# A change to a kernel

A Trainium2 kernel in raw Bass. Each change is traced through the code before it is run; then its result is given, and at the end why.

## The inputs

From the reference program:

~~~python
D_MODEL = 1024
BATCH = 1
SEQ = 512
DEPTH = 1
DEC_BATCH = 8
DEC_SEQ = 8
PAST_LEN = 4096
PAGE_SIZE = 128
D_MIX = D_MODEL
D_ATTN = D_MIX // 2
D_SSM = D_MIX - D_ATTN
HEAD_DIM = 64
N_HEADS = D_ATTN // HEAD_DIM
N_KV_HEADS = N_HEADS
ATTN_SCALE = HEAD_DIM ** -0.5
Q_BLOCK = 128
FORGET_BIAS_INIT = 3.0
SSM_GROUP = 16
N_SSM_GROUPS = D_SSM // SSM_GROUP
SSM_STATE = 64
DT_MIN = 1e-3
DT_MAX = 1e-1
N_EXPERTS = 64
TOP_K = 8
D_EXPERT = 256
D_SHARED = 256
ROUTE_SCALE = 2.5
ROUTER_BIAS_SCALE = 0.01
MOE_BLOCK = 128
RMS_EPS = 1e-6
IN_SPLITS = (D_ATTN, 2 * D_ATTN, 3 * D_ATTN, 3 * D_ATTN + N_HEADS)
D_IN = 3 * D_ATTN + N_HEADS + D_SSM
kernel_name = 'hymba_fox_s5_moe_step'
~~~

The reference program's inputs, by name, type and shape:

~~~text
x_prompt: float32 [1, 512, 1024]
x_sample: float32 [8, 8, 1024]
cache_k: float32 [1, 320, 128, 8, 64]
cache_v: float32 [1, 320, 128, 8, 64]
cache_logf: float32 [1, 320, 128, 8]
page_table: int32 [8, 32]
state_ssm_re: float32 [1, 8, 32, 64]
state_ssm_im: float32 [1, 8, 32, 64]
norm_mix_w: float32 [1, 1024]
w_in: float32 [1, 1024, 2056]
b_forget: float32 [1, 8]
q_norm_w: float32 [1, 64]
k_norm_w: float32 [1, 64]
lambda_re: float32 [1, 32, 64]
lambda_im: float32 [1, 32, 64]
log_dt: float32 [1, 32]
b_re: float32 [1, 32, 64, 16]
b_im: float32 [1, 32, 64, 16]
c_re: float32 [1, 32, 16, 64]
c_im: float32 [1, 32, 16, 64]
d_skip: float32 [1, 512]
w_glu: float32 [1, 512, 512]
b_glu: float32 [1, 512]
attn_out_norm_w: float32 [1, 512]
ssm_out_norm_w: float32 [1, 512]
w_out: float32 [1, 1024, 1024]
norm_ffn_w: float32 [1, 1024]
w_router: float32 [1, 1024, 64]
router_bias: float32 [1, 64]
w_gate_e: float32 [1, 64, 1024, 256]
w_up_e: float32 [1, 64, 1024, 256]
w_down_e: float32 [1, 64, 256, 1024]
w_gate_s: float32 [1, 1024, 256]
w_up_s: float32 [1, 1024, 256]
w_down_s: float32 [1, 256, 1024]
~~~

## The kernel

This version passes the check below. Parts that the changes do not touch are left out, as marked.

~~~python
import concourse.bass as bass
from concourse import mybir
from contextlib import ExitStack
import numpy as np
F32 = mybir.dt.float32
I32 = mybir.dt.int32
BF16 = mybir.dt.bfloat16
ALU = mybir.AluOpType
ACT = mybir.ActivationFunctionType
AX = mybir.AxisListType
P = 128
D = 1024
SEQ = 512
DEC_B, DEC_S = 8, 8
T_S = DEC_B * DEC_S
T = SEQ + T_S
PT = SEQ // P
TT = PT + 1
KD = D // P
# ... lines 20 to 23 left out
KA = DA // P
# ... lines 25 to 32 left out
NE = 64
TOPK = 8
# ... lines 35 to 44 left out
def rows(t):
    return P if t < PT else T_S
# ... lines 47 to 53 left out
    sb = nc.alloc_sbuf_tensor
# ... lines 55 to 78 left out
def project(nc, a, o, m):
    sb, sem = nc.alloc_sbuf_tensor, m.sem
# ... lines 81 to 84 left out
    m.uT = sb("uT", [P, KS, T], F32)
    m.mixT = sb("mixT", [P, KA + KS, T], F32)
# ... lines 87 to 113 left out
    with (
        nc.sbuf_tensor("x_in", [P, TT, D], F32) as x_in,
        nc.sbuf_tensor("vec_rows", [32, P], F32) as vec_rows,
        nc.sbuf_tensor("w_in", [P, KD, D_IN], F32) as w_in,
# ... lines 118 to 126 left out
        nc.sbuf_tensor("after", [P, 2, NH], F32) as after,
# ... lines 128 to 133 left out
    ):
        x_loaded = [sem(f"x_loaded{t}") for t in range(TT)]
        vec_loaded, bc_loaded = sem("vec_loaded"), sem("bc_loaded")
        w_loaded = [sem(f"w_in_loaded{k}") for k in range(KD)]
# ... lines 138 to 149 left out
        spare = m.mixT[:, :, :].rearrange("p a n -> p (a n)")
# ... lines 151 to 153 left out
        with nc.Block(no_gpsimd_drain=True) as block:
            @block.sync
            def _(sp):
# ... lines 157 to 160 left out
                def x_rows(t):
                    src = a["x_prompt"][0, t * P:(t + 1) * P, :] if t < PT else a["x_sample"].rearrange("b s d -> (b s) d")
                    sp.dma_start(x_in[0:rows(t), t, :], src).then_inc(x_loaded[t], 16)
# ... lines 164 to 206 left out
                for c in range(KS):
                    sp.wait_ge(u_done, 2 * c + 2)
                    sp.dma_start(m.u_scr[c * P:(c + 1) * P, :], m.uT[:, c, :]).then_inc(stored, 16)
# ... lines 210 to 282 left out
            def _(pool):
# ... lines 284 to 292 left out
                pool.sem_inc(after_ready, 1)
# ... lines 294 to 311 left out
            def _(dve):
# ... lines 313 to 331 left out
                def normed(t):
                    n = rows(t)
                    dve.wait_ge(sumsq_done, t + 1)
                    dve.tensor_scalar(stat[0:n, 1, t:t + 1], stat[0:n, 0, t:t + 1], 1.0 / D, EPS, ALU.mult, ALU.add).then_inc(ms_done, 1)
# ... lines 336 to 412 left out
            def _(pe):
# ... lines 414 to 489 left out
                for c in range(KS):
# ... lines 491 to 496 left out
                    over_width(pu[:, 1, 0:T_S], P, w, lambda k: xT[:, k, SEQ:T]).then_inc(u_mm, 1)
# ... lines 498 to 517 left out
ENG = mybir.EngineType
GB = 4
N_GB = NG // GB
def mixers(nc, a, o, m):
    sem = m.sem
# ... lines 523 to 552 left out
    m.w_gu = ring[:, :].rearrange("p (s g k n) -> p s g k n", g=2, k=KD, n=DE)
# ... lines 554 to 556 left out
    with ExitStack() as scope:
        sb = lambda *args: scope.enter_context(nc.sbuf_tensor(*args))
        ps = lambda *args: scope.enter_context(nc.psum_tensor(*args))
        flat = lambda x: x[:, :, :].rearrange("p a n -> p (a n)")
# ... lines 561 to 618 left out
        late = flat(m.mixT)[:, KA * T:]
# ... lines 620 to 663 left out
        def pages(sp, cache, place, arrived, n):
            ids = nc.values_load_multi_w_load_instructions(m.page_row[0:1, n * GRP:(n + 1) * GRP], engines=(ENG.SP,), min_val=0, max_val=N_POOL - 1,
                                                         skip_runtime_bounds_check_because="a page table holds numbers of pages of the pool")[1]
            for i in range(GRP):
                sp.dma_start(place[:, i * DA:(i + 1) * DA], cache[0, bass.ds(ids[i], 1)].rearrange("n k h d -> (n k) (h d)")).then_inc(arrived, 16)
# ... lines 669 to 674 left out
        with nc.Block(no_gpsimd_drain=True) as block:
            @block.sync
            def _(sp):
# ... lines 678 to 720 left out
                for i in range(2):
# ... lines 722 to 724 left out
                    sp.dma_start(m.w_out[:, ks, :], a["w_out"][0, i * D // 2:(i + 1) * D // 2].rearrange("(k p) n -> p k n", p=P)).then_inc(w_out_in[i], 16)
# ... lines 726 to 735 left out
            def _(pool):
# ... lines 737 to 741 left out
                pool.sem_inc(q_zero, 1)
# ... lines 743 to 746 left out
                pool.sem_inc(sgn_done, 1)
# ... lines 748 to 750 left out
                pool.sem_inc(pT_zero, 1)
# ... lines 752 to 755 left out
                pool.sem_inc(parts_done, 1)
# ... lines 757 to 762 left out
                pool.sem_inc(heads_done, 1)
                pool.sem_inc(consts_c, 1)
                def turns_of(part, spare):
# ... lines 766 to 786 left out
                    pool.sem_inc(tab_done, 1)
# ... lines 788 to 792 left out
                pool.sem_inc(h_zero, 1)
# ... lines 794 to 978 left out
            def _(dve):
# ... lines 980 to 987 left out
                def past_maximum(p):
                    b, g = divmod(p, PPS)
                    dve.wait_ge(sc_mm, p + 1)
                    dve.tensor_reduce(g_max[:, p:p + 1], ps_sc[:, :], AX.X, ALU.max)
# ... lines 992 to 1004 left out
                def weights_scaled(i):
                    dve.wait_ge(w_out_in[i], 16)
                    for k in range(i * KD // 2, (i + 1) * KD // 2):
# ... lines 1008 to 1025 left out
                def sample_placed(b):
                    dve.wait_ge(oTs_mm, b + 1)
                    oT = ps_pT[:, 0:2 * DEC_S * HP].rearrange("p (a e q) -> p a e q", a=HP, e=2)
                    for e in range(2):
                        rs = slice(e * HD, e * HD + HD)
                        last = dve.tensor_copy(m.mixT[rs, 0:HP, SEQ + b * DEC_S:SEQ + (b + 1) * DEC_S], oT[rs, :, e, :])
                    last.then_inc(oTs_taken, 1)
                def maximum(u):
# ... lines 1034 to 1038 left out
                    dve.tensor_reduce(stat[:, 0:1], ps_s[:, 0:n], AX.X, ALU.max)
# ... lines 1040 to 1053 left out
                def placed(v):
                    i, t, h, n = parts_of(2 * v)
                    dve.wait_ge(oT_mm, v + 1)
                    dve.tensor_copy(m.mixT[:, i, t * P:(t + 1) * P], ps_o[:, 128:256]).then_inc(oT_done, 1)
                def steps():
# ... lines 1059 to 1063 left out
                    dve.tensor_scalar(turns_i[:, :], W(2), float(1 / (2 * np.pi)), None, ALU.mult)
# ... lines 1065 to 1080 left out
                def doubled():
# ... lines 1082 to 1086 left out
                    tt(W(7), W(9), W(10), ALU.subtract)
# ... lines 1088 to 1099 left out
                def factors():
# ... lines 1101 to 1103 left out
                    dve.tensor_scalar(W(7), W(6), 1.0, None, ALU.subtract)
# ... lines 1105 to 1115 left out
                    tt(W(11), W(11), W(12), ALU.subtract)
# ... lines 1117 to 1129 left out
                def power(j):
# ... lines 1131 to 1135 left out
                    tt(re(j), W(12), W(13), ALU.subtract)
                    tt(im(j), W(14), W(15), ALU.add)
                    dve.drain()
                def last_powers():
# ... lines 1140 to 1143 left out
                    dve.sem_inc(consts_done, 1)
# ... lines 1145 to 1150 left out
                def inputs_added():
                    dve.drain()
                    tt(bbar[:, 0], bbar[:, 0], b_tmp[:, 0], ALU.add)
                    tt(bbar[:, 1], bbar[:, 1], b_tmp[:, 1], ALU.subtract)
                    dve.drain()
                    dve.sem_inc(consts_done, 1)
                r0, r1, r2, r3 = (rot[:, i, :, :] for i in range(4))
                of_block = lambda b: slice(b * GB, (b + 1) * GB)
                def rotated(b):
# ... lines 1160 to 1169 left out
                    tt(r2, C, e1, ALU.mult)
                    tt(r3, S, e0, ALU.mult).then_inc(rot_done, 1)
                    dve.drain()
                    tt(r0, r0, r1, ALU.subtract)
                    tt(r2, r2, r3, ALU.add)
                def scanned(b):
                    dve.drain()
                    for g in range(GB):
                        at = b * GB + g
                        for src, dst in ((r0, r1), (r2, r3)):
                            dve.tensor_tensor_scan(dst[:, g, :], decay[:, at:at + 1].to_broadcast((P, NC_P)), src[:, g, :], 0.0, ALU.mult, ALU.add)
                def turned_back(b):
# ... lines 1182 to 1185 left out
                    tt(r2, S, r3, ALU.mult)
# ... lines 1187 to 1190 left out
                    tt(h_blk[:, b % 2, :, 1:NC_P], r0[:, :, 0:NC_P - 1], r2[:, :, 0:NC_P - 1], ALU.add)
                    tt(h_last[:, gs], r0[:, :, NC_P - 1], r2[:, :, NC_P - 1], ALU.add).then_inc(states_done, 1)
                def skip(k):
                    dve.wait_ge(y_back[k], 16)
                    dve.scalar_tensor_tensor(z[:, k, :].rearrange("p (n s) -> p s n", s=L), m.uT[:, k, :].rearrange("p (s n) -> p s n", s=L),
# ... lines 1196 to 1200 left out
                q_new = m.qT[:, :, SEQ:T].rearrange("p a (b i) -> p b a i", i=DEC_S)
# ... lines 1202 to 1212 left out
                dve.tensor_reduce(g_max[:, N_PAIR:N_PAIR + DEC_B], ps_pT[:, 0:T_S].rearrange("p (b t) -> p b t", b=DEC_B), AX.X, ALU.max)
# ... lines 1214 to 1216 left out
                dve.tensor_reduce(second[:, 0:HP], ident[:, :, 1, :], AX.X, ALU.add)
# ... lines 1218 to 1221 left out
                dve.tensor_reduce(second[:, 4:5], second[:, 0:HP], AX.X, ALU.add)
# ... lines 1223 to 1235 left out
                for turn in range(TURNS):
# ... lines 1237 to 1247 left out
                    if at_stream(turn, 1) is not None:
# ... lines 1249 to 1253 left out
                    if at_stream(turn, 0) is not None:
                        streams_back(at_stream(turn, 0))
                    if at_stream(turn, 2) is not None:
# ... lines 1257 to 1285 left out
                    if block_of(turn, 2) is not None:
                        rotated(block_of(turn, 2))
                    if block_of(turn, 3) is not None:
                        scanned(block_of(turn, 3))
                    if block_of(turn, 4) is not None:
                        turned_back(block_of(turn, 4))
                    if skip_of(turn) is not None:
# ... lines 1293 to 1297 left out
            def _(pe):
# ... lines 1299 to 1478 left out
                for turn in range(TURNS):
# ... lines 1480 to 1491 left out
                    if at_stream(turn, 0) is not None:
                        streams_swapped(at_stream(turn, 0))
                    if at_stream(turn, 2) is not None:
# ... lines 1495 to 1503 left out
                    if block_of(turn, 5) is not None:
                        y_block(block_of(turn, 5))
                    if block_of(turn, 1) is not None:
                        e_block(block_of(turn, 1))
                    if block_of(turn, 0) is not None:
# ... lines 1509 to 1513 left out
                    if turn == SKIP_AT + 1:
# ... lines 1515 to 1517 left out
                        for c in range(KS):
                            for k in range(KS):
                                last = pe.matmul(ps_c[:, c * T_S:(c + 1) * T_S], w_glu[:, k, c * P:(c + 1) * P], z[:, k, SEQ:T], start=(k == 0), stop=(k == KS - 1))
                        last.then_inc(glu_s, 1)
                        glu(0)
                    if turn > SKIP_AT + 1 and turn in GLU_AT:
                        glu(GLU_AT.index(turn))
BLK = 32
# ... lines 1526 to 1538 stand in the diff
    for i, name in enumerate(("w_gate_e", "w_up_e")):
        sp.dma_start(m.w_gu[:, s, i, :, :], a[name][0, bass.ds(e, 1)].rearrange("e (p k) n -> p (e k) n", k=KD)).then_inc(m.w_in[s], 16)
def load_down(sp, a, m, e, s):
    sp.dma_start(m.w_dn[:, s, :, :], a["w_down_e"][0, bass.ds(e, 1)].rearrange("e (p j) n -> p (e j) n", j=2)).then_inc(m.w_in[s], 16)
def mix_and_route(nc, a, o, m):
    sem = m.sem
    m.h_dram = nc.dram_tensor("h_dram", (T, D), F32, kind="Internal").ap()
    m.sums = nc.dram_tensor("sums_dram", (T * N_SUM, D), F32, kind="Internal").ap()
    psb = nc.alloc_sbuf_tensor
    m.xres = psb("xres", [P, TT, D], F32)
    m.pos = psb("pos", [P, TT, NE], F32)
    m.pick = psb("pick", [P, TT, NE, N_COL], mybir.dt.bfloat16)
    m.exp_tab = psb("exp_tab", [1, TAB], I32)
# ... lines 1552 to 1558 stand in the diff
    m.sidx = psb("sidx", [P, 2, 1], I32)
    flat = lambda x: x[:, :, :].rearrange("p a n -> p (a n)")
    m.xg = flat(m.kT)[:, 0:2 * D].rearrange("p (b n) -> p b n", b=2)
    m.ys = flat(m.qT)[:, 0:2 * D].rearrange("p (b n) -> p b n", b=2)
    m.w_in = [nc.alloc_semaphore(f"w_in_e{s}") for s in range(RING_W)]
    with ExitStack() as scope:
        sb = lambda *args: scope.enter_context(nc.sbuf_tensor(*args))
        w_out, w_gu_s = m.w_out, m.w_gu_s
        m.w_dn_s = m.v[:, :, :].rearrange("p t n -> p (t n)")[:, 0:2 * D].rearrange("p (j n) -> p j n", j=2)
        w_router = sb("w_router", [P, KD, NE], F32)
# ... lines 1569 to 1577 left out
        gsum = sb("gsum", [P, 2, TT], F32)
        part = m.v[:, :, :].rearrange("p t n -> p (t n)")[:, 2 * D:2 * D + TT * NE].rearrange("p (t e) -> p t e", e=NE)
        zeros = m.w_dn[:, 2, 1, :]
        tok_i = sb("tok_r", [P, 3, TT], I32)
# ... lines 1582 to 1588 stand in the diff
        blk_no = sb("blk_no", [P, TAB // P], F32)
        n_hits = TAB // P * 2 * NE
        hits = m.ssm_rows[:, 0:n_hits].rearrange("p (i a e) -> p i a e", i=TAB // P, a=2)
        found = m.ssm_rows[:, n_hits:n_hits + (2 * TAB // P + 2) * NE].rearrange("p (i e) -> p i e", e=NE)
        entry = sb("entry", [P, 2 * TAB // P + 2], F32)
        free_i = sb("free_i", [1, NE], I32)
        order_i = sb("order_i", [1, TAB // QUAD], I32)
        ps = scope.enter_context(nc.psum_tensor("ps_e8", [P, 8, 512], F32))
        sq = (m.mixT[:, KA:KA + KS, :], m.qT)
        mixed = lambda k: m.mixT[:, k, :] if k < KA else m.kT[:, k - KA, :]
        hT = m.mixT
        actT = m.uT
# ... lines 1601 to 1610 left out
        with nc.Block(no_gpsimd_drain=True) as block:
            @block.sync
            def _(sp):
                for t in range(TT):
                    rows_in = a["x_prompt"][0, t * P:(t + 1) * P, :] if t < PT else a["x_sample"].rearrange("b s d -> (b s) d")
                    sp.dma_start(m.xres[0:rows(t), t, :], rows_in).then_inc(x_again, 16)
# ... lines 1617 to 1620 left out
                sp.dma_start(m.sums.rearrange("(r p) n -> p r n", p=P), zeros.unsqueeze(1).to_broadcast((P, N_SUM * T // P, D))).then_inc(cleared, 16)
                for t in range(TT):
                    sp.wait_ge(h_done, t + 1)
                    sp.dma_start(m.h_dram[t * P:t * P + rows(t), :], h_row[0:rows(t), t % 2, :]).then_inc(h_out[t % 2], 16)
# ... lines 1625 to 1629 left out
                first = registers(nc, mybir.EngineType.SP, m.load_tab, 0, RING_W, 0, NE - 1)
# ... lines 1631 to 1641 left out
            def _(pool):
                pool.memset(score[:, :, :], 1.0)
                pool.memset(zeros, 0.0)
                pool.iota(tok_i[:, 0, :], [[-P, TT]], base=T, channel_multiplier=-1)
# ... lines 1646 to 1648 left out
                pool.sem_inc(iota_done, 1)
                pool.iota(m.slots[:, :], [[1, P]], base=0, channel_multiplier=0, allow_small_or_imprecise_dtypes=True)
                pool.memset(m.none[:, 0:1], float(T))
                pool.memset(m.none[:, 1:2], float(T * N_SUM))
# ... lines 1653 to 1656 left out
            def _(act):
# ... lines 1658 to 1662 left out
                for t in range(TT):
                    n = rows(t)
                    act.wait_ge(x1_done, 2 * t + 2)
                    act.activation(h_row[0:n, t % 2, :], m.xres[0:n, t, :], ACT.Square, accum_out=st[0:n, 0, t:t + 1]).then_inc(ss_done, 1)
# ... lines 1667 to 1676 left out
                for f in range(2):
# ... lines 1678 to 1680 left out
                    act.activation(actT[:, f, SEQ:T], ps[:, b + 1, 0:T_S], ACT.Silu).then_inc(silu_done, 1)
            @block.vector
            def _(dve):
# ... lines 1684 to 1697 left out
                for t in range(TT):
                    n = rows(t)
                    for half in range(2):
                        x1 = m.xres[0:n, t, half * 512:(half + 1) * 512]
# ... lines 1702 to 1708 left out
                    dve.tensor_scalar(st[0:n, 1, t:t + 1], st[0:n, 0, t:t + 1], 1.0 / D, EPS, ALU.mult, ALU.add).then_inc(ms2, 1)
# ... lines 1710 to 1714 left out
                    dve.tensor_scalar(xn[0:n, t % 2, :], m.xres[0:n, t, :], st[0:n, 0, t:t + 1], None, ALU.mult).then_inc(xn2, 1)
# ... lines 1716 to 1725 left out
                dve.tensor_scalar(tok_i[:, 2, :], tok_i[:, 0, :], 7, None, ALU.bitwise_and)
# ... lines 1727 to 1730 left out
                dve.tensor_scalar(tok_f[:, 1, :], tok_f[:, 0, :], float(N_SUM), None, ALU.mult)
                dve.tensor_scalar(tok_f[:, 3, :], tok_f[:, 2, :], float(N_SUM), None, ALU.mult)
# ... lines 1733 to 1745 left out
                dve.drain()
                tt(gate[:, :, :], score[:, :, :], mask[:, :, :], ALU.mult)
                dve.drain()
                dve.tensor_reduce(gsum[:, 0, :], gate[:, :, :], AX.X, ALU.add)
# ... lines 1750 to 1756 stand in the diff
                ts(cnt_i[:, 0, :], ps[:, 3, TT * NE:(TT + 1) * NE], float(P - 1), None, ALU.add)
                dve.drain()
                ts(in2, count, float(2 * BLK), None, ALU.is_le)
                ts(cnt_i[:, 1, :], cnt_i[:, 0, :], P.bit_length() - 1, None, ALU.arith_shift_right)
                dve.drain()
                run(r2, in2)
                ts(n_big, cnt_i[:, 1, :], 1.0, None, ALU.max)
                dve.drain()
                dve.tensor_copy(n_i[:, 0:1], r2[:, NE - 1:NE])
                dve.drain()
                ts(n_i[:, 1:2], n_i[:, 0:1], 2 * P - PAIRED, None, ALU.bitwise_and)
                dve.drain()
                dve.tensor_copy(N2, n_i[:, 1:2])
                dve.drain()
                stt(of2, r2, N2, in2, ALU.is_le, ALU.mult)
                ts(W2, N2, float(MIN_TWO), None, ALU.max)
                dve.drain()
# ... lines 1774 to 1779 stand in the diff
                dve.tensor_copy(n_i[:, 2:3], r3[:, NE - 1:NE])
                dve.drain()
                ts(n_i[:, 3:4], n_i[:, 2:3], 2 * P - TRIPLE, None, ALU.bitwise_and)
                dve.drain()
                dve.tensor_copy(N3, n_i[:, 3:4])
                dve.drain()
# ... lines 1786 to 1823 stand in the diff
                    ts(hits[:, i, 1, :], end, blk_no[:, i:i + 1], None, ALU.is_gt)
                dve.drain()
                ts(tmp, first, float(BLK), 1.0, ALU.mult, ALU.add)
                for i in range(TAB // P):
                    stt(hits[:, i, 0, :], first, blk_no[:, i:i + 1], hits[:, i, 1, :], ALU.is_le, ALU.mult)
                ts(tmp2, order, blk_no[:, 0:1], None, ALU.is_equal)
                dve.drain()
                tt(m.pos[:, :, :], ps[:, 3, 0:TT * NE].rearrange("p (t e) -> p t e", t=TT), tmp.unsqueeze(1).to_broadcast((P, TT, NE)), ALU.add)
                for i, row in ((0, exp_row[:, :]), (TAB // P, order)):
                    tt(found[:, i:i + TAB // P, :], hits[:, :, 0, :], row.unsqueeze(1).to_broadcast((P, TAB // P, NE)), ALU.mult)
                for i, row in ((2 * TAB // P, exp_row[:, :]), (2 * TAB // P + 1, end)):
                    tt(found[:, i, :], tmp2, row, ALU.mult)
                dve.drain()
                dve.tensor_reduce(entry[:, :], found[:, :, :], AX.X, ALU.add).then_inc(cum_done, 1)
# ... lines 1838 to 1847 stand in the diff
                ts(free_i[:, :], ps[0:1, 6, P:P + NE], float(QUAD - 1), None, ALU.add)
                dve.tensor_copy(order_i[:, :], lanes)
                dve.tensor_copy(m.exp_tab[:, :], ps[0:1, 7, 0:TAB])
                dve.drain()
                dve.sem_inc(tables_done, 1)
                ts(m.free_tab[:, :], free_i[:, :], QUAD.bit_length() - 1, None, ALU.arith_shift_right)
                ts(m.use_tab[:, :, 0], order_i[:, :], 1.0, None, ALU.add)
                ts(m.use_tab[:, :, 1], order_i[:, :], RING_W - 1, None, ALU.bitwise_and)
                dve.tensor_copy(cnt_i[:, 0, :], order)
                dve.drain()
# ... lines 1858 to 1863 stand in the diff
                dve.reciprocal(gsum[:, 1, :], gsum[:, 0, :])
                dve.tensor_scalar(gate[:, :, :], gate[:, :, :], 2.5, None, ALU.mult)
                dve.drain()
                tt(gate[:, :, :], gate[:, :, :], over_experts(gsum[:, 1, :]), ALU.mult)
# ... lines 1868 to 1870 left out
                tt(rest[:, :, :], gate[:, :, :], m.pick[:, :, :, 4], ALU.subtract)
# ... lines 1872 to 1874 left out
                tt(part[:, :, :], rest[:, :, :], m.pick[:, :, :, 5], ALU.subtract)
# ... lines 1876 to 1879 left out
                tt(actT[:, 0, SEQ:T], actT[:, 0, SEQ:T], ps[:, 1, 64:64 + T_S], ALU.mult).then_inc(act_done, 1)
                dve.wait_ge(silu_done, 2)
                tt(actT[:, 1, 0:SEQ], actT[:, 1, 0:SEQ], ps[:, 6, :], ALU.mult)
                tt(actT[:, 1, SEQ:T], actT[:, 1, SEQ:T], ps[:, 5, 64:64 + T_S], ALU.mult).then_inc(act_done, 1)
            @block.tensor
            def _(pe):
                def transposes(t):
                    n = rows(t)
# ... lines 1888 to 1895 left out
                def mean_squares():
                    pe.wait_ge(added, 2)
                    for t in range(TT):
                        for i in range(2):
                            last = pe.matmul(ps[0:rows(t), 6, 2 * t + i:2 * t + i + 1], sq[i][:, 0, cols(t)], m.ones[:, 0:1], start=True, stop=True)
                    last.then_inc(ms_mm, 1)
                def router(t):
                    pe.wait_ge(hT_done, 2 * t + 2)
                    for k in range(KD):
                        last = pe.matmul(ps[0:rows(t), 7, t * NE:(t + 1) * NE], hT[:, k, cols(t)], w_router[:, k, :], start=(k == 0), stop=(k == KD - 1))
                    last.then_inc(r_mm, 1)
                def ranks():
                    pe.wait_ge(mask_done, 1)
                    for t in range(TT + 1):
                        tiles = range(min(t + 1, TT))
                        for s in tiles:
                            last = pe.matmul(ps[:, 3, t * NE:(t + 1) * NE], (m.tri_strict if s == t else m.ones)[0:rows(s), :], mask[0:rows(s), s, :],
# ... lines 1913 to 1920 left out
                def shared(f, i, ks, part):
                    for k in ks:
                        w = w_gu_s[:, k, i * DE + f * P:i * DE + (f + 1) * P]
                        if part == 0:
                            last = pe.matmul(ps[:, 4 * f + 2 * i, :], w, hT[:, k, 0:SEQ], start=(k == 0), stop=(k == KD - 1))
                        else:
                            last = pe.matmul(ps[:, 4 * f + 1, i * 64:i * 64 + T_S], w, hT[:, k, SEQ:T], start=(k == 0), stop=(k == KD - 1))
                    return last
                for t in range(TT):
                    n = rows(t)
# ... lines 1931 to 1959 left out
                shared(0, 0, range(0, KD // 2), 0)
                ranks()
                shared(0, 0, range(KD // 2, KD), 0)
                shared(0, 0, range(KD), 1)
                shared(0, 1, range(KD), 0)
                shared(0, 1, range(KD), 1).then_inc(gu_mm, 1)
                entries()
                shared(1, 0, range(KD), 0)
                shared(1, 0, range(KD), 1)
                pe.wait_ge(tables_done, 1)
                shared(1, 1, range(KD), 0)
                shared(1, 1, range(KD), 1).then_inc(gu_mm, 1)
def experts(nc, a, o, m):
    sem = m.sem
    BF = mybir.dt.bfloat16
    use_tab = m.use_tab[:, :, :].rearrange("o s c -> o (s c)")
    with ExitStack() as scope:
        sb = lambda *args: scope.enter_context(nc.sbuf_tensor(*args))
        w_gu, w_dn, w_in = m.w_gu, m.w_dn, m.w_in
# ... lines 1979 to 1985 stand in the diff
        sel = sb("sel", [P, TT, P], BF)
        tg = sb("tg", [P, TT, QUAD, N_COL], BF)
        info = sb("info", [P, 2, N_COL], F32)
        code = sb("code", [P, 2, 2], F32)
        gate = sb("gate_e", [P, 2], F32)
        idx = sb("idx", [P, 2, 1], I32)
# ... lines 1992 to 1998 left out
        sel_done, tg_done, idx_mm, idx_done = (sem(x) for x in ("sel_done", "tg_done", "idx_mm", "idx_done"))
        gathered = [sem("gathered0"), sem("gathered1")]
        scattered = [sem("scattered0"), sem("scattered1")]
# ... lines 2002 to 2012 stand in the diff
                for s in range(RING_W):
                    sp.wait_ge(w_in[s], 48)
                    sp.sem_inc(w_ready, 1)
                expert = free = None
                for e in range(RING_W, NE):
                    s, r = e % RING_W, e // RING_W
                    if s == 0:
                        expert = registers(nc, ENG.SP, m.load_tab, e, RING_W, 0, NE - 1)
                        free = registers(nc, ENG.SP, m.free_tab, e - RING_W, RING_W, 1, 2 * MAX_LOOPS)
                    sp.wait_ge(gu_mm, free[s])
                    load_gate_up(sp, a, m, expert[s], s)
                    if e > RING_W:
                        sp.wait_ge(w_in[s - 1], 48 * (r + 1) if s else 48 * r)
                        sp.sem_inc(w_ready, 1)
                    sp.wait_ge(dn_mm, free[s] * 2)
# ... lines 2028 to 2040 stand in the diff
                    sp.dma_start(dst, m.xres[0:rows(t), t, :]).then_inc(y_out, 16)
                sp.wait_ge(y_out, 16 * TT)
            @block.gpsimd
            def _(pool):
                n_loops = loops(ENG.Pool)
                last_token, last_row = pool.to_reg(T - 1), pool.to_reg(T * N_SUM - 1)
                def gather(b, n_idx):
                    pool.wait_ge(idx_done, n_idx)
                    pool.sem_inc(pool_turns, 1)
                    pool.indirect_dma_start(xg[:, b, :], None, m.h_dram, bass.IndirectOffsetOnAxis(ap=idx[:, b, :], axis=0),
                                            bounds_check=last_token, oob_is_err=False).then_inc(gathered[b], 16)
                def scatter(u):
                    pool.indirect_dma_start(m.sums, bass.IndirectOffsetOnAxis(ap=sidx[:, u, :], axis=0),
                                            ys[:, u, :], None, bounds_check=last_row, oob_is_err=False, compute_op=ALU.add).then_inc(scattered[u], 16)
                for u in range(2):
                    gather(u, u + 1)
                def step_of(i, u):
# ... lines 2058 to 2060 left out
                    if u or not isinstance(i, int):
                        pool.wait_ge(scattered[1 - u], i * 16 + 16 * u)
                    pool.sem_inc(pool_turns, 1)
# ... lines 2064 to 2066 left out
                with pool.Fori(1, n_loops) as i:
# ... lines 2068 to 2070 left out
            def _(act):
                act.sem_inc(y_act, 1)
                n_loops = loops(ENG.Activation)
                def choices(n):
                    experts_of = registers(nc, ENG.Activation, m.exp_tab, n * QUAD, QUAD, 0, NE - 1)
                    if not isinstance(n, int) or n:
                        act.wait_ge(idx_mm, n)
                    for j in range(QUAD):
# ... lines 2079 to 2083 left out
                def step_of(i, u):
# ... lines 2085 to 2089 left out
                    if not isinstance(i, int):
                        act.wait_ge(scattered[u], i * 16)
# ... lines 2092 to 2098 left out
                with act.Fori(1, n_loops) as i:
# ... lines 2100 to 2102 left out
            def _(dve):
                dve.sem_inc(y_dve, 1)
                n_loops = loops(ENG.DVE)
                def select(n):
                    experts_of = registers(nc, ENG.DVE, m.exp_tab, n * QUAD, QUAD, 0, NE - 1)
                    if not isinstance(n, int) or n:
                        dve.wait_ge(idx_mm, n)
                    for j in range(QUAD):
# ... lines 2111 to 2114 left out
                def indices(b, n):
# ... lines 2116 to 2118 left out
                    dve.tensor_scalar(slots[:, :], slots[:, :], float(P), None, ALU.add)
                    dve.scalar_tensor_tensor(code[:, b, :], info[:, b, 0:2], float(TOPK), info[:, b, 2:4], ALU.mult, ALU.add)
                    dve.drain()
                    dve.tensor_tensor(idx[:, b, :], none[:, 0:1], code[:, b, 0:1], ALU.subtract).then_inc(idx_done, 1)
                def destinations(u, step, turn):
                    dve.wait_ge(y_act, step + 1)
                    if turn is not None:
                        dve.wait_ge(scattered[u], turn)
                    dve.tensor_tensor(sidx[:, u, :], none[:, 1:2], code[:, u, 1:2], ALU.subtract)
                    dve.tensor_reduce(gate[:, u:u + 1], info[:, u, 4:N_COL], AX.X, ALU.add).then_inc(gate_done, 1)
# ... lines 2129 to 2134 left out
                def shared_sum(c):
                    t, half = PIECES[c]
                    dve.wait_ge(shared_mm, c + 1)
                    if t < PT:
                        x1 = m.xres[:, t, half * 512:(half + 1) * 512]
                        last = dve.tensor_tensor(x1, x1, ps_sh[:, :], ALU.add)
                    else:
                        for half in range(2):
                            x1 = m.xres[0:T_S, t, half * 512:(half + 1) * 512]
                            last = dve.tensor_tensor(x1, x1, ps_sh[half * T_S:(half + 1) * T_S, :], ALU.add)
                    last.then_inc(shared_added, 1)
                def step_of(i, u, sums_at=None):
# ... lines 2147 to 2149 left out
                    if sums_at is not None and sums_at > BEFORE + 2:
# ... lines 2151 to 2157 left out
                    if sums_at is not None:
                        shared_sum(sums_at)
                    dve.wait_ge(dn_mm, i * 4 + (2 * u + 2))
                    if not isinstance(i, int):
                        dve.wait_ge(scattered[u], i * 16)
                    dve.tensor_scalar(ys[:, u, 512:D], ps_y[:, 1, :], gate[:, u:u + 1], None, ALU.mult).then_inc(y_dve, 1)
                    if sums_at is not None:
                        shared_sum(sums_at + 1)
                for c in range(BEFORE):
                    shared_sum(c)
                xT(0, 2)
                step_of(0, 0, BEFORE)
                step_of(0, 1, BEFORE + 3)
# ... lines 2171 to 2187 stand in the diff
                    if not isinstance(n, int) or n:
                        pe.wait_ge(idx_done, n)
                    for t in range(TT):
                        for j in range(QUAD):
                            at = slice(j * BLK, (j + 1) * BLK)
                            last = pe.matmul(ps_idx[at, 0:N_COL], sel[0:rows(t), t, at], tg[0:rows(t), t, j, :],
                                             start=(t == 0), stop=(t == TT - 1), tile_position=(0, j * BLK))
                    last.then_inc(idx_mm, 1)
                def transposes(b, got, taken, halves=(0, 1)):
                    pe.wait_ge(gathered[b], got)
                    for half in halves:
                        if taken is not None:
                            pe.wait_ge((xT_act, xT_dve)[half], taken)
                        for c in range(4):
                            last = pe.transpose(ps_xT[:, half, c * P:(c + 1) * P], xg[:, b, 4 * half + c:D:KD], m.ident[:, :])
                        last.then_inc(tr_mm, 1)
                def shared(c):
# ... lines 2205 to 2207 left out
                    for j in range(2):
                        if t < PT:
                            last = pe.matmul(ps_sh[:, :], m.uT[:, j, cols(t)], m.w_dn_s[:, j, half * 512:(half + 1) * 512], start=(j == 0), stop=(j == 1))
                        else:
                            for half in range(2):
                                last = pe.matmul(ps_sh[half * T_S:(half + 1) * T_S, :], m.uT[:, j, cols(t)], m.w_dn_s[:, j, half * 512:(half + 1) * 512],
# ... lines 2214 to 2220 left out
                def step_of(step, turn, u, needed, lanes, shared_at=None):
                    blocks = [(slice(j * BLK, (j + n) * BLK), place, (0, j * BLK) if n < QUAD else None) for j, n, place in lanes]
                    if shared_at is not None and shared_at > BEFORE + 2:
# ... lines 2224 to 2227 left out
                    for k in range(KD):
                        for at, place, tile in blocks:
                            last = pe.matmul(ps_gu[at, :].rearrange("p (g n) -> p g n", g=2), xgT[:, u, k, at],
                                             w_gu[:, place, :, k, :].rearrange("p s g n -> p (s g) n"),
                                             start=(k == 0), stop=(k == KD - 1), tile_position=tile)
# ... lines 2233 to 2240 left out
                    if shared_at is not None:
# ... lines 2242 to 2251 left out
                    if shared_at is not None:
# ... lines 2253 to 2259 left out
                step_of(0, 16, 0, 2, TWO[0], BEFORE)
                step_of(1, 32, 1, 4, TWO[1], BEFORE + 3)
                with pe.Fori(1, n_two) as i:
                    for u in range(2):
# ... lines 2264 to 2281 stand in the diff
    def sem(name):
        m.sems.append(nc.alloc_semaphore(name))
        return m.sems[-1]
    m.sem = sem
# ... lines 2286 to 2289 left out
_OUTS = [("y_prompt", (1, SEQ, D)), ("y_sample", (DEC_B, DEC_S, D)),
# ... lines 2291 to 2309 left out
~~~

## The check

Each version is built for the chip and then run in the instruction-level simulator with its race detector on. The run must end, and the outputs must be finite and agree with the reference within bounds. A version can fail by a data race, a semaphore race, a deadlock, NaN or inf, wrong values, a read of memory that it has not written, or a refusal by the build. The simulator fills memory that was never written with NaN and refuses most reads of bytes that still belong to an earlier tile.

## Change 1, to the kernel above

~~~diff
--- before.py
+++ after.py
@@ -1526,13 +1526,15 @@
 QUAD = P // BLK
 PAIRED, TRIPLE = 4, 8
 MIN_TWO = 2 * PAIRED
-MAX_BLK = QUAD * (T * TOPK // P + NE) + 2 * MIN_TWO + 3 * TRIPLE + 2 * QUAD
+LAST = 4
+MAX_BLK = QUAD * (T * TOPK // P + NE) + 2 * MIN_TWO + 3 * TRIPLE + 4 * QUAD
 TAB = 4 * P
 MAX_LOOPS = -(-MAX_BLK // (2 * QUAD))
 N_COL = 7
 assert (2 * MAX_LOOPS + 2) * QUAD <= TAB
 RING_W = 4
 N_SUM = 2
+ROW_EARLY = 0
 def registers(nc, engine, table, at, n, low, high):
     return nc.values_load_multi_w_load_instructions(table[0:1, bass.ds(at, n)], engines=(engine,), min_val=low, max_val=high)[1]
 def load_gate_up(sp, a, m, e, s):
@@ -1552,7 +1554,7 @@
     m.use_tab = psb("use_tab", [1, TAB // QUAD, 2], I32)
     m.load_tab = psb("load_tab", [1, NE], I32)
     m.free_tab = psb("free_tab", [1, NE], I32)
-    m.loop_tab = psb("loop_tab", [1, 3], I32)
+    m.loop_tab = psb("loop_tab", [1, 4], I32)
     m.w_dn = psb("w_dn", [P, RING_W, 2, D], F32)
     m.slots = psb("slots", [P, P], F32)
     m.none = psb("none", [P, 2], F32)
@@ -1582,7 +1584,7 @@
         tok_f = sb("tok_rf", [P, 4, TT], F32)
         cnt = m.t_two[:, :, :, :].rearrange("p j g x -> p (j g x)").rearrange("p (i e) -> p i e", e=NE)
         cnt_i = sb("cnt_i", [P, 2, NE], I32)
-        n_f = sb("n_f", [P, 12], F32)
+        n_f = sb("n_f", [P, 14], F32)
         n_i = sb("n_i", [P, 4], I32)
         loop_f = sb("loop_f", [1, 8], F32)
         exp_row = sb("exp_row", [P, NE], F32)
@@ -1750,7 +1752,8 @@
                 (count, n_big, in2, r2, of2, in3, r3, of3, of4, r4, b4, end, order, first, tmp, tmp2) = (cnt[:, i, :] for i in range(16))
                 stt = dve.scalar_tensor_tensor
                 ts = dve.tensor_scalar
-                N2, N3, W2, W3, B3, B4, O3, O4, ENDS = (n_f[:, i:i + 1] for i in range(9))
+                N2, N3, W2, W3, B3, B4, O3, O4, ENDS, N4, BL, EL, SHIFT, THREES = (n_f[:, i:i + 1] for i in range(14))
+                late, b_late = in3, in2
                 run = lambda out, x: dve.tensor_tensor_scan(out, m.ones[:, 0:NE], x, 0.0, ALU.mult, ALU.add)
                 dve.wait_ge(rank_mm, 1)
                 dve.tensor_copy(count, ps[:, 3, TT * NE:(TT + 1) * NE])
@@ -1774,6 +1777,7 @@
                 stt(in3, count, float(3 * BLK), of2, ALU.is_le, ALU.subtract)
                 ts(B4, W2, 2.0, None, ALU.mult)
                 ts(O4, N2, -1.0, None, ALU.add)
+                ts(N4, N2, -1.0, float(NE), ALU.mult, ALU.add)
                 dve.drain()
                 run(r3, in3)
                 dve.drain()
@@ -1786,38 +1790,57 @@
                 stt(of3, r3, N3, in3, ALU.is_le, ALU.mult)
                 ts(W3, N3, float(TRIPLE), None, ALU.max)
                 ts(O3, N3, -1.0, float(NE - 1), ALU.mult, ALU.add)
+                tt(N4, N4, N3, ALU.subtract)
                 dve.drain()
                 tt(tmp, of2, of3, ALU.add)
+                ts(EL, N4, float(LAST), None, ALU.min)
+                ts(SHIFT, N4, float(-LAST), None, ALU.add)
                 dve.drain()
                 ts(of4, tmp, -1.0, 1.0, ALU.mult, ALU.add)
+                tt(O3, O3, EL, ALU.subtract)
                 dve.drain()
                 run(r4, of4)
                 stt(b4, n_big, float(QUAD), of4, ALU.mult, ALU.mult)
                 dve.drain()
                 run(end, b4)
+                stt(late, r4, SHIFT, of4, ALU.is_gt, ALU.mult)
                 stt(order, r2, -1.0, of2, ALU.add, ALU.mult)
                 stt(tmp, r3, O3, of3, ALU.add, ALU.mult)
                 stt(tmp2, r4, O4, of4, ALU.add, ALU.mult)
                 dve.drain()
-                ts(n_i[:, 0:1], end[:, NE - 1:NE], float(2 * QUAD - 1), None, ALU.add)
+                tt(b_late, b4, late, ALU.mult)
                 tt(order, order, tmp, ALU.add)
+                stt(tmp2, late, N3, tmp2, ALU.mult, ALU.add)
+                dve.drain()
+                dve.tensor_reduce(BL, b_late, AX.X, ALU.add)
+                tt(order, order, tmp2, ALU.add)
+                dve.drain()
+                tt(EL, end[:, NE - 1:NE], BL, ALU.subtract)
+                ts(n_i[:, 2:3], BL, float(2 * QUAD - 1), None, ALU.add)
+                stt(r2, r2, 2.0, of2, ALU.mult, ALU.mult)
+                dve.drain()
+                ts(n_i[:, 0:1], EL, float(2 * QUAD - 1), None, ALU.add)
+                ts(n_i[:, 3:4], n_i[:, 2:3], 8 * P - 2 * QUAD, None, ALU.bitwise_and)
+                stt(end, end, B4, of4, ALU.add, ALU.mult)
                 dve.drain()
                 ts(n_i[:, 1:2], n_i[:, 0:1], 8 * P - 2 * QUAD, None, ALU.bitwise_and)
-                stt(end, end, B4, of4, ALU.add, ALU.mult)
-                stt(r2, r2, 2.0, of2, ALU.mult, ALU.mult)
-                tt(order, order, tmp2, ALU.add)
-                dve.drain()
-                ts(B3, n_i[:, 1:2], float(2 * QUAD), B4, ALU.max, ALU.add)
                 tt(end, end, r2, ALU.add)
                 stt(b4, of2, 2.0, b4, ALU.mult, ALU.add)
                 dve.drain()
+                ts(B3, n_i[:, 1:2], float(2 * QUAD), B4, ALU.max, ALU.add)
+                dve.drain()
                 ts(r3, r3, 3.0, B3, ALU.mult, ALU.add)
-                stt(ENDS, W3, 3.0, B3, ALU.mult, ALU.add)
+                stt(THREES, W3, 3.0, B3, ALU.mult, ALU.add)
                 dve.drain()
                 tt(r3, r3, of3, ALU.mult)
+                tt(SHIFT, THREES, EL, ALU.subtract)
+                ts(ENDS, n_i[:, 3:4], float(2 * QUAD), THREES, ALU.max, ALU.add)
                 dve.drain()
                 tt(end, end, r3, ALU.add)
+                tt(SHIFT, SHIFT, B4, ALU.subtract)
                 stt(b4, of3, 3.0, b4, ALU.mult, ALU.add)
+                dve.drain()
+                stt(end, late, SHIFT, end, ALU.mult, ALU.add)
                 dve.drain()
                 tt(first, end, b4, ALU.subtract)
                 for i in range(TAB // P):
@@ -1838,10 +1861,11 @@
                 tt(m.pos[:, :, :], m.pos[:, :, :], mask[:, :, :], ALU.mult)
                 ts(loop_f[:, 0:1], W2[0:1, :], 1.0 / PAIRED, None, ALU.mult)
                 ts(loop_f[:, 1:2], B3[0:1, :], 1.0 / (2 * QUAD), None, ALU.mult)
-                ts(loop_f[:, 2:3], ENDS[0:1, :], 1.0 / (2 * QUAD), None, ALU.mult)
+                ts(loop_f[:, 2:3], THREES[0:1, :], 1.0 / (2 * QUAD), None, ALU.mult)
+                ts(loop_f[:, 3:4], ENDS[0:1, :], 1.0 / (2 * QUAD), None, ALU.mult)
                 dve.drain()
                 ts(m.pos[:, :, :], m.pos[:, :, :], 1.0, None, ALU.subtract)
-                dve.tensor_copy(m.loop_tab[:, 0:3], loop_f[:, 0:3])
+                dve.tensor_copy(m.loop_tab[:, 0:4], loop_f[:, 0:4])
                 dve.wait_ge(exp_mm, 1)
                 lanes = ps[0:1, 3, 0:TAB].rearrange("o (s j) -> o s j", j=QUAD)[:, :, QUAD - 1]
                 dve.tensor_copy(m.load_tab[:, :], ps[0:1, 6, 0:NE])
@@ -1858,6 +1882,8 @@
                 ts(cnt_i[:, 1, :], cnt_i[:, 0, :], N_SUM - 1, None, ALU.bitwise_and)
                 dve.drain()
                 dve.tensor_copy(tmp2, cnt_i[:, 1, :])
+                dve.drain()
+                tt(tmp2, tmp2, late, ALU.max)
                 dve.drain()
                 tt(m.pick[:, :, :, 3], over_experts(tok_f[:, 3, :]), tmp2.unsqueeze(1).to_broadcast((P, TT, NE)), ALU.subtract)
                 dve.drain()
@@ -1979,7 +2005,9 @@
         flat = lambda x: x[:, :, :].rearrange("p a n -> p (a n)")
         xg, ys, slots, none, sidx = m.xg, m.ys, m.slots, m.none, m.sidx
         xgT = flat(m.mixT)[:, 0:2 * KD * P].rearrange("p (b k n) -> p b k n", b=2, k=KD)
-        sums = [w_gu[:, t // 2, t % 2].rearrange("p k n -> p (k n)") for t in range(TT)]
+        spare = [flat(m.mixT)[:, 2 * KD * P:], flat(m.v), flat(m.uT)]
+        sums_early = [spare[t // 2][:, (t % 2) * D:(t % 2 + 1) * D] for t in range(TT)]
+        sums_late = [w_gu[:, t // 2, t % 2].rearrange("p k n -> p (k n)")[:, 0:D] for t in range(TT)]
         sil = sb("sil", [P, DE], F32)
         act_in = sb("act_in", [P, DE], F32)
         aT = sb("aT_e", [P, 2, P], F32)
@@ -2002,11 +2030,11 @@
         tr_mm, xT_act, xT_dve = sem("tr_mm_e"), sem("xT_act"), sem("xT_dve")
         gu_mm, silu_done, a_done, aT_mm, aT_done = (sem(x) for x in ("gu_mm", "silu_e", "a_done", "aT_mm", "aT_done"))
         dn_mm, y_act, y_dve, gate_done = (sem(x) for x in ("dn_mm_e", "y_act", "y_dve", "gate_e"))
-        sum_in = [sem(f"sum_in{t}") for t in range(TT)]
+        early_in, late_in = ([sem(f"{x}_in{t}") for t in range(TT)] for x in ("early", "late"))
         shared_mm, shared_added = sem("shared_mm"), sem("shared_added")
         sum_done, y_out = sem("sum_done"), sem("y_out")
         def loops(eng):
-            return registers(nc, eng, m.loop_tab, 2, 1, 2, MAX_LOOPS)[0]
+            return registers(nc, eng, m.loop_tab, 3, 1, 2, MAX_LOOPS)[0]
         with nc.Block(no_gpsimd_drain=True) as block:
             @block.sync
             def _(sp):
@@ -2028,13 +2056,19 @@
                     load_down(sp, a, m, expert[s], s)
                 sp.wait_ge(w_in[RING_W - 1], 48 * (NE // RING_W))
                 sp.sem_inc(w_ready, 1)
-                n_loops = loops(ENG.SP)
-                all_gathers, all_scatters = sp.to_reg(n_loops * 16 + 16), sp.to_reg(n_loops * 16)
+                n_three, n_loops = registers(nc, ENG.SP, m.loop_tab, 2, 2, 2, MAX_LOOPS)
+                early_scatters, all_gathers, all_scatters = sp.to_reg(n_three * 16), sp.to_reg(n_loops * 16 + 16), sp.to_reg(n_loops * 16)
+                def sum_rows(k, places, arrived):
+                    for t in range(TT):
+                        src = m.sums[t * P * N_SUM:(t * P + rows(t)) * N_SUM, :].rearrange("(p a) n -> p a n", a=N_SUM)[:, k, :]
+                        sp.dma_start(places[t][0:rows(t), :], src).then_inc(arrived[t], 16)
+                for u in range(2):
+                    sp.wait_ge(scattered[u], early_scatters)
+                sum_rows(ROW_EARLY, sums_early, early_in)
                 for u in range(2):
                     sp.wait_ge(gathered[u], all_gathers)
                     sp.wait_ge(scattered[u], all_scatters)
-                for t in range(TT):
-                    sp.dma_start(sums[t][0:rows(t), :], m.sums[t * P * N_SUM:(t * P + rows(t)) * N_SUM, :].rearrange("(p a) n -> p (a n)", a=N_SUM)).then_inc(sum_in[t], 16)
+                sum_rows(1 - ROW_EARLY, sums_late, late_in)
                 for t in range(TT):
                     sp.wait_ge(sum_done, t + 1)
                     dst = o["y_prompt"][0, t * P:(t + 1) * P, :] if t < PT else o["y_sample"].rearrange("b s d -> (b s) d")
@@ -2171,17 +2205,17 @@
                 with dve.Fori(1, n_loops) as i:
                     for u in range(2):
                         step_of(i, u)
-                for t in range(TT):
-                    n = rows(t)
-                    dve.wait_ge(sum_in[t], 16)
-                    for k in range(N_SUM):
-                        dve.tensor_tensor(m.xres[0:n, t, :], m.xres[0:n, t, :], sums[t][0:n, k * D:(k + 1) * D], ALU.add)
-                        dve.drain()
-                    dve.sem_inc(sum_done, 1)
+                for places, arrived in ((sums_early, early_in), (sums_late, late_in)):
+                    dve.drain()
+                    for t in range(TT):
+                        n = rows(t)
+                        dve.wait_ge(arrived[t], 16)
+                        last = dve.tensor_tensor(m.xres[0:n, t, :], m.xres[0:n, t, :], places[t][0:n, :], ALU.add)
+                        if arrived is late_in:
+                            last.then_inc(sum_done, 1)
             @block.tensor
             def _(pe):
-                n_two, n_four = registers(nc, ENG.PE, m.loop_tab, 0, 2, 2, MAX_LOOPS)
-                n_loops = loops(ENG.PE)
+                n_two, n_four, n_three, n_loops = registers(nc, ENG.PE, m.loop_tab, 0, 4, 2, MAX_LOOPS)
                 def find(n):
                     pe.wait_ge(sel_done, n + 1)
                     pe.wait_ge(tg_done, n + 1)
@@ -2264,18 +2298,22 @@
                         step = i * 2 + u
                         needed = registers(nc, ENG.PE, use_tab, step * 2, 1, 1, NE)[0]
                         step_of(step, i * 16 + 16 * (u + 1), u, needed, TWO[u])
-                with pe.Fori(n_two, n_four) as i:
+                def one_expert(i):
                     for u in range(2):
                         step = i * 2 + u
                         needed, at = registers(nc, ENG.PE, use_tab, step * 2, 2, 0, NE)
                         needed = nc.s_assert_within(needed, 1, NE)
                         at = nc.s_assert_within(at, 0, RING_W - 1)
                         step_of(step, i * 16 + 16 * (u + 1), u, needed, ((0, QUAD, bass.ds(at, 1)),))
-                with pe.Fori(n_four, n_loops, 3) as i:
+                with pe.Fori(n_two, n_four) as i:
+                    one_expert(i)
+                with pe.Fori(n_four, n_three, 3) as i:
                     for v in range(6):
                         step = i * 2 + v
                         needed = registers(nc, ENG.PE, use_tab, step * 2, 1, 1, NE)[0]
                         step_of(step, i * 16 + 16 * (v // 2 + v % 2 + 1), v % 2, needed, THREE[v % 3])
+                with pe.Fori(n_three, n_loops) as i:
+                    one_expert(i)
 def build(nc, a, o):
     m = Memory()
     m.sems = []
~~~

### Trace

1. Hunks in order.
 - Constants: `LAST = 4`, `MAX_BLK` with `4 * QUAD`, `ROW_EARLY = 0`.
 - `loop_tab` 3 to 4 words, `n_f` 12 to 14 columns.
 - Names N4, BL, EL, SHIFT, THREES; `late` is in3, `b_late` is in2.
 - The order/end arithmetic gains a late group behind the threes.
 - `loop_f`/`loop_tab` store THREES and ENDS.
 - `tmp2` gets a max with `late` before pick column 3.
 - `sums` splits into `sums_early` (mixT tail, v, uT) and `sums_late` (w_gu). `sum_in` becomes `early_in`, `late_in`.
 - `loops` reads word 3.
 - SP loads one row per token, twice. DVE adds in two passes.
 - PE gets a fourth loop.

2. Sizes. MAX_BLK = 4*(36+64)+32+24+16 = 472, MAX_LOOPS = 59. The assert gives (118+2)*4 = 480 <= 512. `n_f` unpacks 14 of 14. `loop_f` has 8 words, 4 used. SBUF growth is a few bytes.

3. Do N4 and EL see finished inputs? `ts(N4, N2, -1.0, float(NE)...)` follows the drain after N2's copy. `tt(N4, N4, N3, ...)` comes a drain later, with N3 already drained. EL and SHIFT come after the next drain, and `tt(O3, O3, EL, ...)` after another. N2 is a multiple of 4 and N3 a multiple of 8, so N4 is a multiple of 4 and EL is 0 or 4.

4. Are the aliases free? in2 is last read in `stt(of2, r2, N2, in2...)`, and in3 in `stt(of3, ...)`. Both precede the new writes with drains between. Printed code does not overwrite those two rows of cnt before the final `tt(tmp2, tmp2, late, ALU.max)`, which has drains on both sides.

5. Orders by hand, N2=24, N3=24, N4=16. Twos take 0..23. Early fours, r4=1..12, take 24..35. O3 = 63-24-4 = 35, so threes take 36..59. Late, r4 > 12: r4+23+24 gives 60..63. This is a permutation. With N4=0, `of4` is zero everywhere and no expert is late.
 Slot places: threes begin at 36, a multiple of 4, so `THREE[v % 3]` still meets slot 0 first.

6. Block ends. For a late expert: end = cum + B4, then plus SHIFT = THREES - EL - B4, where EL is now end_last - BL. The result is THREES + cum - EL, so late blocks start exactly at THREES. EL is rewritten only after O3 consumed it two drains earlier. SHIFT is rewritten after `late` read it. `n_i[:, 2:4]` is reused after N3 was copied out.
 The in-place chain end, +r2, +r3, +late*SHIFT has a drain before each link. THREES is written after B3's drain and read after another. B4 = 2*W2 is a multiple of 8, rounded fours are a multiple of 8, and 3*W3 is a multiple of 24. All four loop counts are whole, and n_three - n_four is a multiple of 3.

7. Could a scatter name one row twice? Twos and threes put at most two order-adjacent experts in a step, and their parities still differ, since the threes' orders moved together. A late expert owns whole steps (b4 = n_big*QUAD), so forcing all late rows to row 1 cannot duplicate an index inside one DMA. The destination is 2*token + tmp2, so late work never touches row 0.

8. Is row 0 complete when SP reads it? Iterations 0..n_three-1 hold every block below THREES. Each adds 16 to `scattered[u]`, so `n_three * 16` is the right count. Could a later scatter's increments fill in? The Trainium skill, on the semaphore increment of 16, warns of two DMAs in flight on one semaphore. Here `pool.wait_ge(scattered[1 - u], i * 16 + 16 * u)` puts each scatter behind the previous one's full count, so that warning does not apply.

9. Early read against late scatters: SP reads `[:, 0, :]` of sums while late accumulates may write `[:, 1, :]`. The rows are disjoint 4 KiB runs. The skill's warning on accumulating DMAs concerns the same bytes, and these are different. Whether the detector resolves indirect rows or takes the whole tensor is not shown; a small residue stays.

10. Who still uses the early places? mixT is 8*576 = 4608 columns; xgT takes 0..2047 and the tail 2048..4095 is used. v's first 2048 columns are `w_dn_s`, and uT is actT; both are read by PE `shared` only up to steps 0 and 1. `scattered >= 16*n_three` follows from dn_mm of much later PE matmuls, through y and Pool, and PE matmuls complete in program order. uT has 4*576 = 2304 columns, enough for t=4. These DMAs follow the last reader.

11. Late places: slots 0..2 of w_gu after all gathers and scatters, with SP having waited each w_in. Columns 0..1023 of 2048 are written. No PE read remains.

12. DVE tail. A drain opens each pass, so the second read of xres sees the first add. For t=4, 64 rows are loaded and 64 added. `sum_done` rises only in the late pass, five times, matching `sp.wait_ge(sum_done, t + 1)`. No wait on `sum_in` is left in printed code.

13. PE loops. `registers(..., 0, 4, 2, MAX_LOOPS)` unpacks two, four, three, loops in the stored order, and SP reads words 2 and 3. Minimums: n_two >= 4, others larger. In `one_expert`, the turn i*16+16*(u+1) is the fours' formula and does not depend on which zone it serves. Loops meet end to end, so gathers and steps still match on Pool, ACT and DVE, which run to word 3.
 Weight release: ends rise with order, so `free` for experts 60..63 waits on the threes' ends, which PE reaches before them. SP reaches its early wait only after all loads, and nothing in the loops waits for SP's sums. No cycle.

14. Padding steps: an odd count of early four-steps leaves an empty step with order 0, so needed 1 and place 0, reading slot 0 while SP may refill it. Its rows are out of range and never scattered, so values survive; a race report would depend on the counts. This same rounding existed for the fours zone, but the split changes its parity: N4-4 plus the early experts' extra steps. An odd count needs an odd number of extra steps on the early side. The printed lines do not show the counts. The late zone's pad has no refill behind it.

15. Weighing. Arithmetic, aliases, counts and hazards close. The riskiest new access is the early row-0 read beside late scatters, closed by `tt(tmp2, tmp2, late, ALU.max)` with the `early_scatters` wait. Residual risks are a race over a padding step or over sums. The forecast is a pass.

Verdict before the run: it passes the check (chance of passing: 77 in 100).

### Result

The version passed the check. It also gave the right result on a Trainium2 chip.

## Why change 1 passed

A near version failed with a semaphore race:

~~~text
SemaphoreRace: SP (I-14877) increments semaphore 127:sum_in0 from 16 to 32 and is not ordered after DVE (I-15954)'s wait for it >= 16, which can be met by SP (I-14868) (incremented it to 16) and also by this update: on hardware the wait may pass after either.
~~~

From that version to this one:

~~~diff
--- before.py
+++ after.py
@@ -2031,5 +2031,5 @@
         gu_mm, silu_done, a_done, aT_mm, aT_done = (sem(x) for x in ("gu_mm", "silu_e", "a_done", "aT_mm", "aT_done"))
         dn_mm, y_act, y_dve, gate_done = (sem(x) for x in ("dn_mm_e", "y_act", "y_dve", "gate_e"))
-        sum_in = [sem(f"sum_in{t}") for t in range(TT)]
+        early_in, late_in = ([sem(f"{x}_in{t}") for t in range(TT)] for x in ("early", "late"))
         shared_mm, shared_added = sem("shared_mm"), sem("shared_added")
         sum_done, y_out = sem("sum_done"), sem("y_out")
@@ -2059,15 +2059,15 @@
                 n_three, n_loops = registers(nc, ENG.SP, m.loop_tab, 2, 2, 2, MAX_LOOPS)
                 early_scatters, all_gathers, all_scatters = sp.to_reg(n_three * 16), sp.to_reg(n_loops * 16 + 16), sp.to_reg(n_loops * 16)
-                def sum_rows(k, places):
+                def sum_rows(k, places, arrived):
                     for t in range(TT):
                         src = m.sums[t * P * N_SUM:(t * P + rows(t)) * N_SUM, :].rearrange("(p a) n -> p a n", a=N_SUM)[:, k, :]
-                        sp.dma_start(places[t][0:rows(t), :], src).then_inc(sum_in[t], 16)
+                        sp.dma_start(places[t][0:rows(t), :], src).then_inc(arrived[t], 16)
                 for u in range(2):
                     sp.wait_ge(scattered[u], early_scatters)
-                sum_rows(ROW_EARLY, sums_early)
+                sum_rows(ROW_EARLY, sums_early, early_in)
                 for u in range(2):
                     sp.wait_ge(gathered[u], all_gathers)
                     sp.wait_ge(scattered[u], all_scatters)
-                sum_rows(1 - ROW_EARLY, sums_late)
+                sum_rows(1 - ROW_EARLY, sums_late, late_in)
                 for t in range(TT):
                     sp.wait_ge(sum_done, t + 1)
@@ -2206,11 +2206,11 @@
                     for u in range(2):
                         step_of(i, u)
-                for k, places in enumerate((sums_early, sums_late)):
+                for places, arrived in ((sums_early, early_in), (sums_late, late_in)):
                     dve.drain()
                     for t in range(TT):
                         n = rows(t)
-                        dve.wait_ge(sum_in[t], 16 * (k + 1))
+                        dve.wait_ge(arrived[t], 16)
                         last = dve.tensor_tensor(m.xres[0:n, t, :], m.xres[0:n, t, :], places[t][0:n, :], ALU.add)
-                        if k:
+                        if arrived is late_in:
                             last.then_inc(sum_done, 1)
             @block.tensor
~~~

The easiest place to break was the hand-over of the two row reads. SP issues `sum_rows(ROW_EARLY, ...)` and later `sum_rows(1 - ROW_EARLY, ...)`, and between them it waits only on `gathered` and `scattered`, never on the arrival of the first reads. In the near version both sets raised `sum_in[t]`, and DVE waited for 16 and later for 32. The message names that: SP's increment from 16 to 32 on `sum_in0` is not ordered after DVE's wait for 16, and can meet it too. The deciding rule stands in the message and in the Trainium skill's DMA page: when two DMAs in flight share a semaphore, engine completions of the second can fill the count of the first, so each in-flight transfer that is waited for alone needs its own.

`early_in, late_in = (...)` with `.then_inc(arrived[t], 16)` and `dve.wait_ge(arrived[t], 16)` gives every DMA its own semaphore, so 16 can only mean that transfer. The kernel before the change read each tile once per `sum_in[t]`, which protected it.

`scattered` is counted through many scatters too, but there Pool waits `scattered[1 - u]` before the next one, so the increments are ordered. Late work stays off row 0 through `tt(tmp2, tmp2, late, ALU.max)`. The near version on a chip: not run.

The trace in hindsight. The forecast was right. Step 8 raised the deciding rule, two DMAs in flight on one semaphore, but applied it only to `scattered`; step 12 noted that no `sum_in` wait was left and never said why `early_in` and `late_in` must be separate. Step 3 is false in "comes a drain later": five drains stand between the two writes of N4. Step 6 is false in "two drains earlier": five drains stand between O3's use of EL and its rewriting. Both errors are harmless to the ordering. Step 2 is false in its sizes: `MIN_TWO = 2 * PAIRED` is 8, so `2 * MIN_TWO` is 16, MAX_BLK is 456, MAX_LOOPS is 57 and the assert gives 464 <= 512, which still holds. Step 13 is false in "n_two >= 4": W2 is at least 8 and is divided by `PAIRED`, so n_two is at least 2, which still meets the lower bound of 2 given to `registers`. The pass shows no report for the doubt of step 9 over rows of `sums`, nor for step 14's padding step on the tested routing. Step 14 rested on unprinted counts, and its claim that values survive was an assumption.

To carry over. When one DMA per tile is split into two that may both be in flight, and a wait counts only the first, check that each raises its own semaphore, or that the second is issued only after the first one's full count or after that wait.
